# A change to a kernel

A Trainium2 kernel in raw Bass. Each change is traced through the code before it is run; then its result is given, and at the end why.

## The inputs

From the reference program:

~~~python
D_MODEL = 1024
BATCH = 1
SEQ = 128
DEPTH = 2
DEC_BATCH = 1
DEC_SEQ = 256
PAST_LEN = 128
GRID_W = 64
MOD_CHUNKS = 6
EPS = 1e-6
POOL_WIDTH = D_MODEL // 2
POOL_GROUPS = 4
POOL_GROUP_W = POOL_WIDTH // POOL_GROUPS
POOL_WINDOWS = (2, 4, 8, 16)
N_Q_HEADS = 8
N_KV_HEADS = 2
GQA_GROUP = N_Q_HEADS // N_KV_HEADS
HEAD_DIM = 64
ATTN_WIDTH = N_Q_HEADS * HEAD_DIM
KV_WIDTH = N_KV_HEADS * HEAD_DIM
WINDOW = 128
BLOCK = 128
ROPE_BASE = 10000.0
ATTN_SCALE = HEAD_DIM ** -0.5
SSD_HEADS = 16
SSD_HEADDIM = 64
SSD_INNER = SSD_HEADS * SSD_HEADDIM
SSD_GROUPS = 2
HEADS_PER_GROUP = SSD_HEADS // SSD_GROUPS
D_STATE = 128
CONV_W = 5
CHUNK = 128
CONV_CH = SSD_INNER + 2 * SSD_GROUPS * D_STATE
N_BRANCH = 3
D_FF = 4 * D_MODEL
IN_SIZES = (POOL_WIDTH, ATTN_WIDTH, KV_WIDTH, KV_WIDTH, SSD_INNER, CONV_CH, 2 * SSD_HEADS, N_BRANCH * D_MODEL)
IN_COLS = sum(IN_SIZES)
kernel_name = "hybrid_pool_swa_ssd_prefix_dit_step"
~~~

The reference program's inputs, by name, type and shape:

~~~text
x_prompt: float32 [1, 128, 1024]
x_sample: float32 [1, 256, 1024]
cache_k: float32 [1, 2, 128, 2, 64]
cache_v: float32 [1, 2, 128, 2, 64]
state_ssd: float32 [1, 2, 2, 16, 64, 128]
c: float32 [1, 1024]
c_ctx: float32 [1024]
w_mod: float32 [2, 1024, 6144]
b_mod: float32 [2, 6144]
norm1_g: float32 [2, 1024]
norm2_g: float32 [2, 1024]
w_in: float32 [2, 1024, 6944]
pool_w: float32 [2, 4, 128, 128]
pool_scale: float32 [2, 512]
w_pool_o: float32 [2, 512, 1024]
q_norm_g: float32 [2, 64]
k_norm_g: float32 [2, 64]
attn_sink: float32 [2, 8]
w_attn_o: float32 [2, 512, 1024]
conv_w: float32 [2, 5, 1536]
conv_b: float32 [2, 1536]
dt_bias: float32 [2, 2, 16]
a_log: float32 [2, 2, 16]
d_skip: float32 [2, 16]
ssd_norm_g: float32 [2, 1024]
w_ssd_o: float32 [2, 1024, 1024]
w_out: float32 [2, 1024, 1024]
w_mlp1: float32 [2, 1024, 4096]
w_mlp2: float32 [2, 4096, 1024]
~~~

## The kernel

This version passes the check below. Parts that the changes do not touch are left out, as marked.

~~~python
from contextlib import ExitStack
import numpy as np
import concourse.bass as bass
from concourse import mybir
F32 = mybir.dt.float32
F32R = mybir.dt.float32r
ALU = mybir.AluOpType
ACT = mybir.ActivationFunctionType
AX_X = mybir.AxisListType.X
P = 128
D = 1024
KT = D // P
DEPTH = 2
CTX = 128
LAT = 256
T = CTX + LAT
TT = T // P
EPS = 1e-6
HD = 64
NQ, NKV = 8, 2
NQK = NQ + NKV
# ... lines 22 to 25 left out
SH = 16
HG = 8
# ... lines 28 to 37 left out
CVW = CTX + 2 + LAT
PPW = 8 + CTX + 8 + LAT + 8
SEG = ((0, CTX), (CTX, T))
STEPS_OF = {"mod1": 1, "mod2": 1, "kvd": 3, "q": 3, "z": 3}
# ... lines 42 to 47 stand in the diff
LATE_AFTER = {6 + 4 * e: e for e in range(LATE)}
# ... lines 49 to 78 left out
        fill = [u for name, n in POOL_FILL + SSD_FILL for u in run(l, name, n)]
# ... lines 80 to 88 left out
ORDER = unit_order()
UNIT = {u: n for n, u in enumerate(ORDER)}
# ... lines 91 to 95 left out
RAW = 8
# ... lines 97 to 99 left out
for _n, (_l, _name, _i) in enumerate(ORDER):
    STEP_ENDS.append((STEP_ENDS[-1] if _n else 0) + STEPS_OF.get(_name, 2))
    _loads[_n % RAW] += 32 if _name == "kvd" else 16
    LOADS.append(_loads[_n % RAW])
# ... lines 104 to 109 stand in the diff
    def claim(tile, among=(0, 1, 2, 3)):
# ... lines 111 to 114 left out
        used[b] = tile
# ... lines 116 to 138 left out
        fill = [(name, i) for name, n in POOL_FILL for i in range(n)]
# ... lines 140 to 143 left out
GATES = {"gpa": 0, "gpb": 1, "gaa": 2, "gab": 3, "gsa": 4, "gsb": 5}
GATED = {"poa": 0, "pob": 1, "aoa": 2, "aob": 3, "so": 4}
# ... lines 146 to 152 stand in the diff
CONST_FIRST = CONST["upper"][0]
def constants():
    out = np.zeros((P, CONST_COLS), np.float32)
    r = np.arange(P)
    def put(name, value):
        a, b = CONST[name]
        out[:value.shape[0], a:b] = value.reshape(value.shape[0], -1)
# ... lines 160 to 167 left out
    rope = np.zeros((P, 2, 2, HD), np.float32)
    for t in range(2):
        pos = t * P + r
        for half, at in enumerate((pos // GRID_W, pos % GRID_W)):
# ... lines 172 to 176 left out
    edge = np.zeros((P, 4, 2, 8), np.float32)
    for g, w in enumerate(WINDOWS):
        for i in range(8):
            edge[:, g, 0, i] = w / (min(i + w // 2, CTX) - max(i - w // 2, 0))
            at = CTX - 8 + i
            edge[:, g, 1, i] = w / (min(at + w // 2, CTX) - max(at - w // 2, 0))
    put("edge", edge)
# ... lines 184 to 192 stand in the diff
                  norm2_g, w_in, pool_w, pool_scale, w_pool_o, q_norm_g, k_norm_g, attn_sink, w_attn_o, conv_w,
                  conv_b, dt_bias, a_log, d_skip, ssd_norm_g, w_ssd_o, w_out, w_mlp1, w_mlp2,
                  y_prompt, y_sample, new_k, new_v, new_state):
    def rows(w):
# ... lines 197 to 215 left out
    with ExitStack() as ctx:
        def sb(name, shape, dt=F32):
            return ctx.enter_context(nc.sbuf_tensor(name, shape, dt))
        def sb_two_types(name, name_r, shape):
            offset = (nc.sbuf_base + 31) // 32 * 32
            return sb(name, shape), nc.alloc_sbuf_tensor_at(name_r, shape, F32R, offset=offset)
        def sem(name):
            return ctx.enter_context(nc.semaphore(name))
        slots = [sb_two_types(f"raw{i}", f"wlo{i}", [P, 1024]) for i in range(RAW)]
        raw, wlo = [r[:] for r, _ in slots], [w[:] for _, w in slots]
        whi = sb("whi", [P, WS, 1024], F32R)
        xT = sb("xT", [P, KT, T])
        def rows_of(name):
# ... lines 229 to 235 stand in the diff
        blo += [lo[:] for _, lo in gate2_blo]
        arena_g = sb("arena_g", [P, 4 * T + KT * T])
        arena_s = sb("arena_s", [P, 7680])
# ... lines 239 to 247 left out
        tb = sb("tb", [P, 4, 392])
        rows_a = sb("rows_a", [100, P])
        rows_b = sb("rows_b", [48, P])
# ... lines 251 to 258 left out
        dts = sb("dts", [P, 14, TT * 2 * SH])
        small = sb("small", [P, 112])
        bank = [ctx.enter_context(nc.psum_tensor(f"bank{i}", [P, 512], F32)) for i in range(4)]
        seg_ps = ctx.enter_context(nc.psum_tensor("seg_ps", [P, 2, 512], F32))
        y_ps = ctx.enter_context(nc.psum_tensor("y_ps", [P, 2, 512], F32))
        aux = y_ps[:, 1, :]
        ybank = y_ps[:, 0, :]
        def const(name):
            a, b = CONST[name]
            return cst[:, a:b]
        ident, upper, lower, ones = const("ident"), const("upper"), const("lower"), const("ones")
# ... lines 270 to 277 stand in the diff
        crow = arena_s[0:16, 0:P]
        modrows = {(0, 1): arena_s[:, 3072:3584]}
        for at in ((0, 0), (1, 0), (1, 1)):
# ... lines 281 to 288 left out
        hot = const("hot")
# ... lines 290 to 295 left out
        ew = arena_s[:, 0:2048].rearrange("p (b h i) -> p b h i", b=2, h=HG)
# ... lines 297 to 307 left out
        cpad = arena_s[:, 6544:6544 + 2 * CPW].rearrange("p (j t) -> p j t", j=2)
# ... lines 309 to 321 stand in the diff
            return (pcol[:, 0:60].rearrange("p (w j) -> p w j", w=CONV_W), pcol[:, 60:72], pcol[:, 72:80], pcol[:, 80:88],
                    pcol[:, 88:92], pcol[:, 92:100], pcol[:, 100:148])
# ... lines 324 to 329 stand in the diff
        yhalf = small[:, 100:106]
# ... lines 331 to 334 left out
        raw_loaded = [sem(f"raw_loaded{i}") for i in range(RAW)]
        hi_ready, lo_ready, gemm_step = sem("hi_ready"), sem("lo_ready"), sem("gemm_step")
# ... lines 337 to 347 left out
        qkv_ready, qksq_ready, qkn_ready, qkrot_ready = (sem("qkv_ready"), sem("qksq_ready"), sem("qkn_ready"),
                                                         sem("qkrot_ready"))
        qkT_done, qkT_ready = sem("qkT_done"), sem("qkT_ready")
        scores_ready, nbias_ready, probs_exp, sexp_ready, probs_ready = (sem("scores_ready"), sem("nbias_ready"),
                                                            sem("probs_exp"), sem("sexp_ready"), sem("probs_ready"))
# ... lines 353 to 355 left out
        cpad_ready, conv_ready, silu_ready, xtm_done, xtm_ready = (sem("cpad_ready"), sem("conv_ready"),
# ... lines 357 to 373 stand in the diff
        gate_ready, gated_ready, merged_step, merged_full, m_hi, m_ready = (sem("gate_ready"), sem("gated_ready"),
# ... lines 375 to 391 left out
        def step_end(l, name, i, m=None):
            u = UNIT[l, name, i]
            return STEP_ENDS[u] if m is None else STEP_ENDS[u] - STEPS_OF.get(name, 2) + m + 1
# ... lines 395 to 425 left out
        def tm_cols(i):
            return slice(i * P, (i + 1) * P)
        CV = ((0, P), (CTX + 2, CTX + 2 + P), (CTX + 2 + P, CVW))
        @block.sync
        def _(sp):
            sp.dma_start(xbuf[:, 0, :], x_prompt.rearrange("b s d -> (b s) d")).then_inc(x_loaded, 16)
            sp.dma_start(xbuf[:, 1:3, :], x_sample.rearrange("b (t s) d -> s (b t) d", s=P)).then_inc(x_loaded, 16)
            sp.dma_start(cst[:, 0:CONST_FIRST], consts[:, 0:CONST_FIRST]).then_inc(const_loaded, 16)
            sp.dma_start(crow[0:8, :], c_ctx.rearrange("(r p) -> r p", p=P)).then_inc(cond_loaded, 16)
            sp.dma_start(crow[8:16, :], c.rearrange("b (r p) -> (b r) p", p=P)).then_inc(cond_loaded, 16)
            def issue(l, name, i, src, width):
                u = UNIT[l, name, i]
                nk = src.shape[0] // P
                if u >= RAW:
# ... lines 440 to 445 stand in the diff
                issue(l, name, i, w[k0:k0 + 512, c0:c0 + 256], 256)
            def mod(l, name, i):
                wide(l, name, i, w_mod_r, l * D + (i % 4) * 256, (i // 4 + (4 if name == "mod2" else 0)) * 512)
            def columns_in(l):
                if l:
                    sp.wait_ge(pcol_ready, l)
# ... lines 452 to 476 left out
            for l in range(DEPTH):
# ... lines 478 to 528 left out
                def store_states(g):
                    for e in range(2):
                        sp.wait_ge(state_staged, (l * 2 + g) * 2 + e + 1)
# ... lines 532 to 536 left out
                for r, (load, name, i) in enumerate(rounds):
                    load(name, i)
                    if r == 0:
# ... lines 540 to 545 stand in the diff
                        (gate_unit if name in GATES else out_unit)(name, i)
                        first_mod2("fill", fills.index((name, i)))
                    if name == "gaa":
                        sp.wait_ge(pmix_done, l * 4 + 4)
                        sp.wait_ge(conv_ready, l * 12 + 12)
                        load_states(0)
                    if name == "aob":
                        store_states(0)
                        sp.wait_ge(state_out, (l * 2 + 1) * 32)
# ... lines 555 to 608 left out
        def _(pe):
# ... lines 610 to 623 left out
            for l in range(DEPTH):
# ... lines 625 to 760 left out
                def x_transposes(j):
                    pe.wait_ge(silu_ready, l * 12 + j + 1)
                    if j == 0:
                        pe.wait_ge(qkv_ready, l * 6 + 6)
                    if j >= 2:
                        pe.wait_ge(xtm_ready, l * 10 + j - 1)
                    src = tb[:, 2 + j % 2, 0:CVW] if j < 8 else bc_cm[:, j - 8, :]
# ... lines 768 to 776 stand in the diff
                        if n >= 2:
# ... lines 778 to 780 left out
                        for i in range(4):
                            src = qk[:, n, tm_cols(i)] if n < TT else kdup[:, i, tm_cols(n - TT)]
                            ins = nc.tensor.transpose(qkT_at[n][:, tm_cols(i)], src, ident)
                        ins.then_inc(qkT_done, 1)
# ... lines 785 to 790 stand in the diff
                    if name == "xbc":
                        qk_transposes({7: (0, 1), 9: (2, 3), 10: (4,)}.get(i, ()))
                def scores(i):
                    t, hp = PAIRS[i]
                    a, b = (384, 512) if t == 0 else (0, 384)
                    if i >= 1:
                        pe.wait_ge(probs_exp, l * 24 + 2 * i)
                    for h in range(2):
                        part = slice(64 * h, 64 * h + 64)
                        ins = nc.tensor.matmul(seg_ps[:, h, 0:b - a], qT[part, hp, tm_cols(t)], kT[part, hp // 2, a:b],
                                               start=True, stop=t == 0)
                    if t:
                        at = P if t == 1 else 0
# ... lines 804 to 835 left out
                def fill(n=1, between=None):
                    for _ in range(n):
                        name, i = fillers[filled[0]]
                        filled[0] += 1
                        if name in GATES:
                            gemm_cm(name, i, ahi, alo, 4 * (i % 2), i % 2 == 0, i % 2 == 1, between=between)
                            continue
                        if name == "poa" and i == 0:
                            pe.wait_ge(pmix_ready, l * 4 + 4)
                        if name == "aoa" and i == 0:
                            pe.wait_ge(attn_ready, l * 12 + 12)
                        gemm_cm(name, i, bhi, blo, 4 if name[0] == "a" else 0, True, True, between=between)
# ... lines 848 to 858 left out
                for i in range(12):
                    fill(between=lambda: half_way(i))
# ... lines 861 to 894 stand in the diff
                        pe.wait_ge(attn_ready, l * 12 + 12)
                    if t or g:
                        pe.wait_ge(y_free, (l * 2 + g) * 3 + t)
                    for h in range(HG):
                        ins = nc.tensor.matmul(ybank[:, h * 64:h * 64 + 64], ew[:, (g + t) % 2, h, :],
                                               xbuf[:, t, (g * HG + h) * 64:(g * HG + h) * 64 + 64], start=h == 0, stop=h == 7,
                                               skip_group_check=True)
                    ins.then_inc(ydiag_done, 1)
                for g in range(2):
                    def state_sum(n, t):
                        single(g, n)
                        pe.wait_ge(dtxd_ready, (l * 2 + g) * 4 + n - 2)
                        nc.tensor.matmul(aux, b_tm[:, t, tm_cols(g)], dtxd[:, n - 3, :], start=True, stop=True).then_inc(aux_done, 1)
# ... lines 908 to 919 left out
                    def yoff(n, t, e, s):
                        single(g, n)
                        a, b = CV[t]
                        nc.tensor.matmul(aux, bc_cm[:, 2 + g, a:b], st[:, s, :], start=True, stop=True).then_inc(aux_done, 1)
                    def inner_products():
                        single(g, 0)
                        for t, (a, b) in enumerate(CV):
                            ins = nc.tensor.matmul(aux[:, tm_cols(t)], bc_cm[:, g, a:b], bc_cm[:, 2 + g, a:b], start=True, stop=True,
                                                   skip_group_check=True)
                        ins.then_inc(aux_done, 1)
                    slot = SSD_SLOTS[g]
                    if g:
# ... lines 932 to 958 stand in the diff
                    fill(slot[5])
                    fill(slot[8])
# ... lines 961 to 974 left out
                        mod_columns(0, 1)
# ... lines 976 to 982 stand in the diff
                for k in range(KT):
# ... lines 984 to 1042 left out
        def _(act):
# ... lines 1044 to 1058 left out
            for l in range(DEPTH):
# ... lines 1060 to 1062 left out
                def done(name, i, m=None, of=l):
                    act.wait_ge(gemm_step, step_end(of, name, i, m))
# ... lines 1065 to 1164 left out
                def first_tap(b):
                    for j in (2 * b, 2 * b + 1):
# ... lines 1167 to 1171 left out
                        nc.scalar.activation(tb[:, 2 + j % 2, 0:CVW], cpad[:, j % 2, 0:CVW], ACT.Identity, bias=convb[:, j:j + 1],
                                             scale=convw[:, 0, j:j + 1]).then_inc(tap_ready, 1)
# ... lines 1174 to 1178 left out
                def x_copies(b):
                    for j in (2 * b, 2 * b + 1):
# ... lines 1181 to 1183 left out
                        nc.scalar.copy(dst, src).then_inc(xtm_ready, 1)
                def pool_in(b):
                    ahead("pool", 2 * b + 1)
                    for m in range(2):
# ... lines 1188 to 1191 left out
                        nc.scalar.copy(pu[:, g, 16 + CTX:16 + T], src[:, CTX:T]).then_inc(pu_ready, 1)
                def kdup_rows():
                    act.wait_ge(qkrot_ready, l + 1)
                    act.wait_ge(param_loaded, (l + 1) * 9 * 16)
                    for n, src in enumerate((qk[:, 1, 512:640], qk[:, 2, 512:640], kvc[:, 0, :], qk[:, 0, 512:640])):
# ... lines 1197 to 1202 stand in the diff
                        if n < TT:
                            dst, src = qT[:, :, tm_cols(n)], qkT_at[n].rearrange("p (h t) -> p h t", h=4)
                        else:
                            dst, src = kT[:, n - TT, :], qkT_at[n]
                        nc.scalar.copy(dst, src).then_inc(qkT_ready, 1)
                if l == 0:
                    act.wait_ge(rest_loaded, 16)
                    for n, name in enumerate(("ident", "mask1", "mask2")):
                        nc.scalar.copy(mask_r[:, n, :], const(name)).then_inc(tri_ready, 1)
# ... lines 1212 to 1214 left out
                nc.scalar.activation(rsq, ssq, ACT.Sqrt, bias=eps, scale=1.0 / HD).then_inc(qkroot_ready, 1)
                for b in range(6):
# ... lines 1217 to 1222 stand in the diff
                        pool_in(0)
# ... lines 1224 to 1265 left out
                def fill(n=1, between=None):
                    for _ in range(n):
                        name, i = filler[filled[0]]
                        filled[0] += 1
                        ahead(name, i)
                        if between:
                            between()
                        if name in GATES and i % 2 == 1:
                            gate_rows(name, i)
                fill()
                prob_exp(0)
                for i in range(12):
# ... lines 1278 to 1280 left out
                    nc.scalar.copy(probT[:, :, 0:n * P], y_ps[:, :, 0:n * P]).then_inc(pT_ready, 1)
                    if i < 11:
# ... lines 1283 to 1311 stand in the diff
                    return signal
                for g in range(2):
                    def keep(n, dst, signal, value):
                        evac(g, n, dst, signal)
                        act.wait_ge(signal, value)
# ... lines 1317 to 1335 stand in the diff
                    for t in range(TT):
                        i = 3 * n + t
# ... lines 1338 to 1417 left out
        def _(dve):
# ... lines 1419 to 1431 left out
            def link(ins):
                linked[0] += 1
                ins.then_inc(dve_link, 1)
                dve.wait_ge(dve_link, linked[0])
# ... lines 1436 to 1445 left out
            for l in range(DEPTH):
# ... lines 1447 to 1450 left out
                def done(name, i, m=None):
                    dve.wait_ge(gemm_step, step_end(l, name, i, m))
# ... lines 1453 to 1598 left out
                def qk_rope():
                    qkh = qk.rearrange("p t (h d) -> p t h d", d=HD)
                    rt = rtmp.rearrange("p t (h d) -> p t h d", d=HD)
                    for t in (1, 2):
# ... lines 1603 to 1606 left out
                        for j in range(2):
                            half = s[:, :, j, :].unsqueeze(1).to_broadcast([P, NQK, 2, 16])
# ... lines 1609 to 1615 left out
                def softplus():
                    dve.wait_ge(kvd_ready, (l + 1) * TT)
                    by_t = lambda v: v.rearrange("p (t h) -> p t h", t=TT)
                    wide = lambda v: v.unsqueeze(1).to_broadcast([P, TT, 2 * SH])
                    nc.vector.tensor_tensor(by_t(dtv), by_t(dtr), wide(dtb), ALU.add).then_inc(dt_step, 1)
                    dve.wait_ge(dt_step, l * 4 + 1)
                    nc.vector.scalar_tensor_tensor(dta, dtv, -1.0, dtv, ALU.mult, ALU.max).then_inc(dt_step, 1)
                    dve.wait_ge(dt_act, l * 4 + 1)
                    nc.vector.tensor_scalar(dtw, dte, 1.0, None, ALU.add).then_inc(dt_step, 1)
# ... lines 1625 to 1627 left out
                    link(nc.vector.reciprocal(dtd, dtd))
                    dve.wait_ge(dt_act, l * 4 + 3)
                    link(nc.vector.tensor_tensor(dtl, dtl, dtd, ALU.mult))
# ... lines 1631 to 1645 stand in the diff
                qk_norm()
# ... lines 1647 to 1692 left out
                def fill(n=1, between=None):
                    for _ in range(n):
                        name, i = filler[filled[0]]
                        filled[0] += 1
                        ahead(name, i)
                        if between and name not in GATED:
                            between()
                        if name not in GATED:
                            continue
                        half, attn = name[2] == "b", name[0] == "a"
                        for m in range(2):
                            k = 4 * half + 2 * i + m
                            at = 8 * attn + k
                            done(name, i, m)
                            gated(k, at, (l, name, 2 * i + m), mtmp if attn else merged[:, k, :], gate[k % 4] if attn else merged[:, k, :])
                            if attn:
                                dve.wait_ge(gated_ready, l * 24 + at + 1)
                                link(nc.vector.tensor_tensor(merged[:, k, :], merged[:, k, :], mtmp, ALU.add))
                            if m == 0 and between:
                                between()
# ... lines 1713 to 1722 left out
                for i in range(12):
# ... lines 1724 to 1732 left out
                    if i == 1 or i == 3:
# ... lines 1734 to 1758 stand in the diff
                def skip_columns(g):
                    diag = tb[:, 3, 0:T].rearrange("p (t n) -> p t n", t=TT)
                    link(nc.vector.tensor_tensor(diag, cbs[:], ident.unsqueeze(1).to_broadcast([P, TT, P]), ALU.mult))
                    link(nc.vector.tensor_reduce(cb_diag[:], diag, AX_X, ALU.add))
                    back = dta.rearrange("p (t e h) -> p t e h", t=TT, e=2)[:, :, 1, g * 8:g * 8 + 8]
                    link(nc.vector.tensor_tensor(skips[:, g], back, cb_diag[:].unsqueeze(2).to_broadcast([P, TT, HG]), ALU.mult))
# ... lines 1765 to 1771 stand in the diff
                def next_state(g, n, t, e, src, dst):
# ... lines 1773 to 1775 left out
                    nc.vector.tensor_tensor(st[:, dst, :], st[:, dst, :], aux, ALU.add).then_inc(aux_free, 1)
                def y_diag(g, t):
                    cols = slice(g * 512, g * 512 + 512)
                    dve.wait_ge(xd_ready, (l * 2 + g) * 3 + t + 1)
                    dve.wait_ge(ydiag_done, (l * 2 + g) * 3 + t + 1)
                    dve.wait_ge(dtxd_ready, (l * 2 + g) * 4 + (4, 2, 1)[t])
                    nc.vector.tensor_tensor(xbuf[:, t, cols], dtx[:, (g + t) % 2, :], ybank, ALU.add).then_inc(y_free, 1)
                    dve.wait_ge(y_free, (l * 2 + g) * 3 + t + 1)
# ... lines 1784 to 1789 left out
                for g in range(2):
                    def take_products():
# ... lines 1792 to 1794 left out
                        nc.vector.tensor_copy(cbs[:], aux[:, 0:T].rearrange("p (t n) -> p t n", t=TT)).then_inc(aux_free, 1)
                        dve.wait_ge(aux_free, (l * 2 + g) * 11 + 1)
                    slot = SSD_SLOTS[g]
# ... lines 1798 to 1804 left out
                    fill(slot[1])
                    weigh(g, 0)
                    fill(slot[2])
                    pick(g, 1)
                    next_state(g, 3, 2, 1, 1, 3)
                    weigh(g, 1)
                    fill(slot[3])
                    next_state(g, 4, 1, 0, 0, 2)
                    y_diag(g, 0)
                    fill(slot[4])
                    y_diag(g, 1)
# ... lines 1816 to 1938 left out
        def _(pool):
            pool_links = [0]
            def link(ins):
                pool_links[0] += 1
                ins.then_inc(pool_link, 1)
                pool.wait_ge(pool_link, pool_links[0])
# ... lines 1945 to 1957 left out
            for l in range(DEPTH):
                for g in range(4):
# ... lines 1960 to 1971 left out
                    for a, b in ((8, 8 + CTX), (16 + CTX, 16 + T)):
# ... lines 1973 to 1986 stand in the diff
                                                   xbuf[:, t, g * 512:g * 512 + 512].rearrange("p (h d) -> p h d", d=HD),
                                                   values.unsqueeze(2).to_broadcast([P, HG, HD]), ALU.mult)
                def skip_rows(g, t):
# ... lines 1990 to 1992 left out
                    if n >= 2:
                        pool.wait_ge(y_free, l * 6 + n - 1)
                    weighted(dtx[:, n % 2, :], skips[:, g, t, :], g, t).then_inc(xd_ready, 1)
                for g in range(2):
# ... lines 1997 to 2016 stand in the diff
                if l + 1 < DEPTH:
# ... lines 2018 to 2037 left out
~~~

## The check

Each version is built for the chip and then run in the instruction-level simulator with its race detector on. The run must end, and the outputs must be finite and agree with the reference within bounds. A version can fail by a data race, a semaphore race, a deadlock, NaN or inf, wrong values, a read of memory that it has not written, or a refusal by the build. The simulator fills memory that was never written with NaN and refuses most reads of bytes that still belong to an earlier tile.

## Change 1, to the kernel above

~~~diff
--- before.py
+++ after.py
@@ -42,6 +42,9 @@
 POOL_FILL = (("gpa", 4), ("gpb", 4), ("poa", 2), ("pob", 2))
 SSD_FILL = (("gaa", 4), ("aoa", 2), ("gab", 4), ("aob", 2), ("gsa", 4), ("gsb", 2))
 SSD_SLOTS = ((1, 1, 1, 1, 1, 1, 1, 1, 1), (1, 1, 1, 1, 1, 1, 1, 1, 0))
+FILLS = [(name, i) for name, n in POOL_FILL + SSD_FILL for i in range(n)]
+ROWS_AFTER = (11, 14, 16, 18, 23, 25)
+SUMS_AFTER = ("xbc", 4)
 MOD_GAP = 4
 MOD_START = 4
 LATE = 12
@@ -104,6 +107,7 @@
     if _name[0:3] != "mod":
         SPLIT.append(_n)
 SPLIT_AT = {u: n for n, u in enumerate(SPLIT)}
+ROWS_AT = {UNIT[(l,) + FILLS[f]] + RAW: (l, n) for l in range(DEPTH) for n, f in enumerate(ROWS_AFTER)}
 def tile_banks():
     banks, used = {}, {0: None, 1: None, 2: None, 3: None}
     lru = [0, 1, 2, 3]
@@ -146,7 +150,7 @@
 CONST = {}
 _c = 0
 for _name, _n in (("ident", P), ("ones", P), ("comb", 16), ("eps", 1), ("upper", P), ("lower", P), ("mask1", P), ("mask2", P),
-                  ("rope", 2 * 2 * HD), ("edge", 4 * 16), ("slot", 10), ("hot", 63), ("after", P)):
+                  ("rope", 2 * 2 * HD), ("edge", 4 * 16), ("hot", 63), ("after", P)):
     CONST[_name] = (_c, _c + _n)
     _c += _n
 CONST_COLS = _c
@@ -184,9 +188,6 @@
     put("after", (r[:, None] > r[None, :]).astype(np.float32))
     put("eps", np.full((P, 1), EPS, np.float32))
     put("hot", np.tile(np.eye(1, 63, 31, dtype=np.float32), (P, 1)))
-    kinds = np.zeros((6, 8), np.float32)
-    kinds[:, 0:4] = ((1, -1, -1, 1), (0, 1, 0, -1), (0, 0, 1, 1), (1, 1, 0, 0), (1, 1, 0, 0), (0, 0, 1, 1))
-    put("slot", np.concatenate([kinds[:, r % 32 // 4].T, (r[:, None] % 4 == np.arange(4)[None, :]).astype(np.float32)], 1))
     put("comb", np.tile(np.kron(np.eye(8), [[1, 0], [0, 1], [1, 0], [0, 1]]), (4, 1)).astype(np.float32))
     return out
 def backbone_step(nc, consts, x_prompt, x_sample, cache_k, cache_v, state_ssd, c, c_ctx, w_mod, b_mod, norm1_g,
@@ -229,7 +230,8 @@
             t = sb(name, [P, KT, T + 2], F32R)
             return t, [t[:, k, 0:T] for k in range(KT)]
         (ahi_all, ahi), (alo_all, alo) = rows_of("ahi"), rows_of("alo")
-        bhi_all, blo_low = sb("bhi", [P, KT, T], F32R), sb("blo", [P, 4, T], F32R)
+        ahead_rows, bhi_all = sb_two_types("ahead_rows", "bhi", [P, KT, T])
+        back_rows, blo_low = sb_two_types("back_rows", "blo", [P, 4, T])
         bhi, blo = [bhi_all[:, k, :] for k in range(KT)], [blo_low[:, k, :] for k in range(4)]
         gate2_blo = [sb_two_types(f"gate2_{k}", f"blo{k}", [P, T]) for k in range(4, 8)]
         gate2 = [g[:] for g, _ in gate2_blo]
@@ -270,8 +272,6 @@
         rope = const("rope").rearrange("p (t s d) -> p t s d", t=2, s=2)
         edge = const("edge").rearrange("p (g e i) -> p g e i", g=4, e=2)
         comb, eps = const("comb"), const("eps")
-        hi_part, full_part, keep_row, unit_row, keep_col, unit_col = (const("slot")[:, i:i + 1] for i in range(6))
-        own_head = const("slot")[:, 6:10]
         backward = const("after").bitcast(mybir.dt.int32)
         tri = (upper, lower)
         qkT_at = (ybank, aux, ybank, aux, ybank)
@@ -309,13 +309,9 @@
         mtmp = tb[:, 2, 0:T]
         rstd2 = arena_s[:, 0:T]
         sq_sum = arena_g[:, 0:T]
-        acs_hi = bhi_all[:, 2:4, :].rearrange("p k t -> p (k t)")
-        acs_col = bhi_all[:, 2:4, :].rearrange("p k t -> p (k t)").rearrange("p (i n) -> p i n", n=P)
-        acs_row = bhi_all[:, 0:2, :].rearrange("p k t -> p (k t)")
-        adt_slots = tb[:].rearrange("p a b -> p (a b)")[:, 0:6 * P]
-        acs_part = tb[:].rearrange("p a b -> p (a b)")[:, 0:6 * P]
-        log_slots = tb[:].rearrange("p a b -> p (a b)")[:, 6 * P:12 * P]
-        spread = blo_low[:].rearrange("p k t -> p (k t)")[:, 0:8 * P].rearrange("p (b h i) -> p b h i", b=2, h=4)
+        to_rows = (ahead_rows[:].rearrange("p k t -> p (k t)")[:, 0:HG * P],
+                   back_rows[:].rearrange("p k t -> p (k t)")[:, 0:HG * P])
+        acs_dram = nc.dram_tensor("acs_rows", (DEPTH, 2, TT * SH, P), F32).ap()
         ytmp = tb[:].rearrange("p a b -> p (a b)")[:, 0:512]
         def columns(l):
             pcol = pcols[:, l, :]
@@ -324,6 +320,13 @@
         qg, kg, sink = bcast[:, 0:64], bcast[:, 64:128], bcast[:, 128:136]
         dtb, alog, dskip = bcast[:, 136:168], bcast[:, 168:200], bcast[:, 200:216]
         (dtr, dtv, dta, dte, dtw, dtl, dtm, dtd, dtf, adt, acs, eac, etot, wdec) = [dts[:, i] for i in range(14)]
+        acs_total, total, lead = dts[:, 10:12].rearrange("p i n -> p (i n)"), eac, dtv
+        def by_dir(v, e):
+            return v.rearrange("p (e t h) -> p e t h", e=2, t=TT)[:, e]
+        def by_tile(v, e):
+            return v.rearrange("p (t e h) -> p t e h", t=TT, e=2)[:, :, e, :]
+        def head_at(t, e, g):
+            return e * TT * SH + t * SH + g * HG
         nsink, nmax, nbias, sadd, sexp = (small[:, 0:8], small[:, 8:10], small[:, 10:12], small[:, 12:14],
                                           small[:, 14:16])
         den, rden, ysum, yrs = small[:, 16:18], small[:, 18:20], small[:, 20:23], small[:, 24:27]
@@ -357,17 +360,17 @@
                                                    sem("silu_ready"), sem("xtm_done"), sem("xtm_ready"))
         pu_ready, pooled_ready, pmix_done, pmix_hi, pmix_ready = (sem("pu_ready"), sem("pooled_ready"),
                                                    sem("pmix_done"), sem("pmix_hi"), sem("pmix_ready"))
-        acsT_done, acsT_ready, rows_ready, spread_ready = (sem("acsT_done"), sem("acsT_ready"), sem("rows_ready"),
-                                                           sem("spread_ready"))
+        rows_ready, rows_stored, lead_ready, total_used = (sem("rows_ready"), sem("rows_stored"), sem("lead_ready"),
+                                                           sem("total_used"))
+        to_loaded = [sem(f"to_loaded{e}") for e in range(2)]
         dt_step, dt_act, adt_ready, cum_done, acs_ready, rem_ready, decay_ready, wdec_ready = (
             sem("dt_step"), sem("dt_act"), sem("adt_ready"), sem("cum_done"), sem("acs_ready"), sem("rem_ready"),
             sem("decay_ready"), sem("wdec_ready"))
         aux_done, aux_free = sem("aux_done"), sem("aux_free")
         skip_ready, dtxd_ready, xd_ready = sem("skip_ready"), sem("dtxd_ready"), sem("xd_ready")
         st_ready = sem("st_ready")
-        seg_taken = sem("seg_taken")
-        seg_done, exp_ready, w_ready, ydiag_done, y_free = (sem("seg_done"), sem("exp_ready"), sem("w_ready"),
-                                                            sem("ydiag_done"), sem("y_free"))
+        ahead_exp, back_exp, picked, w_ready, ydiag_done, y_free = (sem("ahead_exp"), sem("back_exp"), sem("picked"),
+                                                                    sem("w_ready"), sem("ydiag_done"), sem("y_free"))
         state_loaded, state_staged, state_out = sem("state_loaded"), sem("state_staged"), sem("state_out")
         zs_ready, yz_ready, ysq_ready, yn_ready, ytrans, ssd_hi, ssd_ready = (sem("zs_ready"), sem("yz_ready"),
                           sem("ysq_ready"), sem("yn_ready"), sem("ytrans"), sem("ssd_hi"), sem("ssd_ready"))
@@ -440,6 +443,19 @@
                     sp.wait_ge(gemm_step, STEP_ENDS[u - RAW])
                 sp.dma_start(raw[u % RAW].rearrange("p (k n) -> p k n", k=1024 // width)[:, 0:nk, 0:src.shape[1]],
                              src.rearrange("(k p) n -> p k n", p=P)).then_inc(raw_loaded[u % RAW], 16)
+                if u in ROWS_AT:
+                    load_rows(*ROWS_AT[u])
+            def load_rows(l, n):
+                g, t = n // TT, n % TT
+                if n == 0:
+                    sp.wait_ge(rows_stored, (l + 1) * 32)
+                    sp.wait_ge(gemm_step, step_end(l, "pob", 1))
+                for e, used in enumerate((ahead_exp, picked)):
+                    if n:
+                        sp.wait_ge(used, l * 6 + n)
+                    src = acs_dram[l, e, t * SH + g * HG:t * SH + g * HG + HG, :]
+                    sp.dma_start(to_rows[e], src.rearrange("(o h) i -> o (h i)", o=1).to_broadcast([P, HG * P]))\
+                        .then_inc(to_loaded[e], 16)
             def wide(l, name, i, w, k0, c0):
                 issue(l, name, i, w[k0:k0 + 256, c0:c0 + 512], 512)
             def tall(l, name, i, w, k0, c0):
@@ -540,6 +556,9 @@
                         sp.wait_ge(qkn_ready, l + 1)
                         sp.dma_start(new_k_r[l * P:l * P + P, :], qk[:, 0, 512:640]).then_inc(kv_out, 16)
                         sp.dma_start(new_v_r[l * P:l * P + P, :], val[:, 0, :]).then_inc(kv_out, 16)
+                        sp.wait_ge(rows_ready, l + 1)
+                        for e, src in enumerate((rows_a[0:TT * SH, :], rows_b[:])):
+                            sp.dma_start(acs_dram[l, e], src).then_inc(rows_stored, 16)
                 fills = [(name, i) for name, n in POOL_FILL + SSD_FILL for i in range(n)]
                 for name, n in SSD_FILL:
                     for i in range(name == "gaa", n):
@@ -768,9 +787,22 @@
                     for t, (a, b) in enumerate(CV):
                         ins = nc.tensor.transpose(seg_ps[:, j % 2, tm_cols(t)], src[:, a:b], ident)
                     ins.then_inc(xtm_done, 1)
+                def decay_sums():
+                    pe.wait_ge(adt_ready, l + 1)
+                    pe.wait_ge(qkv_ready, l * 6 + 6)
+                    for e in range(2):
+                        nc.tensor.matmul(ybank[0:TT * SH, e * P:e * P + P], adt[:, e * TT * SH:(e + 1) * TT * SH], tri[e], start=True,
+                                         stop=True, skip_group_check=True)
+                    for e in range(2):
+                        a = 2 * P + e * TT * SH
+                        nc.tensor.matmul(ybank[:, a:a + TT * SH], tri[e], adt[:, e * TT * SH:(e + 1) * TT * SH], start=True, stop=True,
+                                         skip_group_check=True)
+                    nc.tensor.matmul(ybank[:, 2 * P + 96:2 * P + 192], ones, adt, start=True, stop=True, skip_group_check=True)\
+                        .then_inc(cum_done, 1)
                 def qk_transposes(tiles):
                     for n in tiles:
                         if n == 0:
+                            pe.wait_ge(acs_ready, l + 1)
                             pe.wait_ge(qkrot_ready, l + 1)
                             if l:
                                 pe.wait_ge(modc_ready, l * 2 + 2)
@@ -785,6 +817,8 @@
                 for name, i in IN_ORDER:
                     gemm_cm(name, i, ahi, alo, 4 * (i % 2), i % 2 == 0, i % 2 == 1)
                     first_mod2(name, i)
+                    if (name, i) == SUMS_AFTER:
+                        decay_sums()
                     if name == "xbc" and i >= 2 and i % 2:
                         x_transposes(i - 3)
                         x_transposes(i - 2)
@@ -861,34 +895,10 @@
                     prob_transposes(i)
                     if 0 <= i - MIX_ROUND < 4:
                         pool_mix(i - MIX_ROUND)
-                pe.wait_ge(adt_ready, l + 1)
-                pe.wait_ge(probs_exp, l * 24 + 24)
-                for i in range(6):
-                    ins = nc.tensor.matmul(seg_ps[:, i // 4, tm_cols(i % 4)], adt_slots[:, tm_cols(i)], tri[i % 2], start=True, stop=False,
-                                           skip_group_check=True)
-                    ins = nc.tensor.matmul(seg_ps[:, i // 4, tm_cols(i % 4)], log_slots[:, tm_cols(i)], ident, start=False, stop=True,
-                                           skip_group_check=True)
-                ins.then_inc(acsT_done, 1)
                 pv(11)
-                for t in range(TT):
-                    for e in range(2):
-                        at = t * 32 + e * 16
-                        nc.tensor.matmul(aux[:, at:at + 16], tri[e], adt[:, at:at + 16], start=True, stop=True,
-                                         skip_group_check=True)
-                ins = nc.tensor.matmul(aux[:, 96:192], ones, adt, start=True, stop=True, skip_group_check=True)
-                ins.then_inc(cum_done, 1)
                 def single(g, n):
                     if n or g:
                         pe.wait_ge(aux_free, (l * 2 + g) * 11 + n)
-                def seg(g, i):
-                    if i or g:
-                        pe.wait_ge(seg_taken, (l * 2 + g) * 6 + i)
-                    pe.wait_ge(spread_ready, (l * 2 + g) * 6 + i + 1)
-                    for half in range(2):
-                        part = slice(64 * g + 32 * half, 64 * g + 32 * half + 32)
-                        ins = nc.tensor.matmul(seg_ps[:, half, :], acs_row[part, tm_cols(i)],
-                                               spread[part, i % 2].rearrange("p h i -> p (h i)"), start=True, stop=True)
-                    ins.then_inc(seg_done, 1)
                 def ydiag(g, t):
                     pe.wait_ge(w_ready, (l * 2 + g) * 3 + t + 1)
                     if t == 0 and g == 0:
@@ -932,27 +942,20 @@
                         fill(slot[0], inner_products)
                     else:
                         fill(slot[0])
-                        pe.wait_ge(decay_ready, l + 1)
                         inner_products()
-                    seg(g, 0)
                     first_mod2("fill", (13, 22)[g])
                     pe.wait_ge(state_loaded, (l * 2 + g + 1) * 32)
                     transposes4(1, stage[:, 1])
-                    seg(g, 1)
                     fill(slot[1])
                     transposes4(2, stage[:, 2])
-                    seg(g, 2)
                     fill(slot[2])
                     ydiag(g, 0)
                     state_sum(3, 2)
-                    seg(g, 3)
                     fill(slot[3])
                     state_sum(4, 1)
                     fill(slot[4])
-                    seg(g, 4)
                     end_state(5, 0)
                     ydiag(g, 1)
-                    seg(g, 5)
                     if g == 0:
                         first_mod2("fill", 17)
                     end_state(6, 1)
@@ -976,7 +979,6 @@
                 for i in range(2, 4):
                     gemm_cm("gsb", i, ahi, alo, 4 * (i % 2), i % 2 == 0, i % 2 == 1)
                 pe.wait_ge(yn_ready, l * TT + TT)
-                pe.wait_ge(seg_taken, (l + 1) * 12)
                 pe.wait_ge(aux_free, (l + 1) * 22)
                 pe.wait_ge(modc_ready, l * 2 + 2)
                 spare = (seg_ps[:, 0, :], seg_ps[:, 1, :], ybank, aux)
@@ -1197,6 +1199,11 @@
                         nc.scalar.copy(kdup[:, n, :].rearrange("p (h a d) -> p h a d", h=2, a=2),
                                        src.rearrange("p (h d) -> p h d", h=2).unsqueeze(2).to_broadcast([P, 2, 2, 64]))\
                             .then_inc(kdup_ready, 1)
+                def decay_copies():
+                    act.wait_ge(cum_done, l + 1)
+                    nc.scalar.copy(rows_a[0:TT * SH, :], ybank[0:TT * SH, 0:P])
+                    nc.scalar.copy(rows_b[:], ybank[0:TT * SH, P:2 * P]).then_inc(rows_ready, 1)
+                    nc.scalar.copy(acs_total, ybank[:, 2 * P:2 * P + 192]).then_inc(acs_ready, 1)
                 def qk_copies(tiles):
                     for n in tiles:
                         act.wait_ge(qkT_done, l * 5 + n + 1)
@@ -1217,6 +1224,8 @@
                     conv_in(b)
                     if b:
                         x_copies(b - 1)
+                    if b == 2:
+                        decay_copies()
                     first_tap(b)
                     qk_copies({3: (0, 1), 4: (2, 3), 5: (4,)}.get(b, ()))
                     if b == 0:
@@ -1283,29 +1292,23 @@
                         prob_exp(i + 1)
                     if 0 <= i - MIX_ROUND < 4:
                         pool_round(i - MIX_ROUND)
-                act.wait_ge(acsT_done, l + 1)
-                done("pob", 1)
-                acsT = seg_ps[:].rearrange("p b n -> p (b n)")[:, 0:6 * P]
-                nc.scalar.copy(acs_hi, acsT).then_inc(acsT_ready, 1)
-                nc.scalar.activation(acs_part, acsT, ACT.Copy, scale=full_part).then_inc(acsT_ready, 1)
                 attn_round(11)
-                act.wait_ge(cum_done, l + 1)
-                nc.scalar.copy(acs, aux[:, 0:96]).then_inc(acs_ready, 1)
-                nc.scalar.activation(eac, aux[:, 0:96], ACT.Exp).then_inc(acs_ready, 1)
-                nc.scalar.activation(etot, aux[:, 96:192], ACT.Exp).then_inc(acs_ready, 1)
                 act.wait_ge(rem_ready, l + 1)
                 nc.scalar.activation(wdec, dtm, ACT.Exp).then_inc(decay_ready, 1)
-                def seg_copy(g, t):
-                    act.wait_ge(seg_done, (l * 2 + g) * 6 + 2 * t + 1)
-                    n = g * 3 + t
-                    if n >= 2:
+                nc.scalar.activation(etot, total, ACT.Exp).then_inc(total_used, 1)
+                act.wait_ge(total_used, l + 1)
+                nc.scalar.activation(eac, acs, ACT.Exp).then_inc(decay_ready, 1)
+                act.wait_ge(lead_ready, l + 1)
+                def row_exp(g, t, e):
+                    n = g * TT + t
+                    act.wait_ge(to_loaded[e], (l * 6 + n + 1) * 16)
+                    if n >= 2 and e == 0:
                         act.wait_ge(ydiag_done, l * 6 + n - 1)
-                    nc.scalar.copy(ew[:, (g + t) % 2].rearrange("p h i -> p (h i)"), seg_ps[:].rearrange("p b n -> p (b n)"))\
-                        .then_inc(seg_taken, 1)
-                def seg_exp(g, t):
-                    act.wait_ge(seg_taken, (l * 2 + g) * 6 + 2 * t + 2)
-                    rows = ew[:, (g + t) % 2].rearrange("p h i -> p (h i)")
-                    nc.scalar.activation(rows, rows, ACT.Exp).then_inc(exp_ready, 1)
+                    for h in range(HG):
+                        row = to_rows[e][:, tm_cols(h)]
+                        a = head_at(t, e, g) + h
+                        ins = nc.scalar.activation(row if e else ew[:, n % 2, h, :], row, ACT.Exp, bias=lead[:, a:a + 1])
+                    ins.then_inc((ahead_exp, back_exp)[e], 1)
                 def evac(g, n, dst, signal):
                     act.wait_ge(aux_done, (l * 2 + g) * 11 + n + 1)
                     nc.scalar.copy(dst, aux).then_inc(signal, 1)
@@ -1317,19 +1320,19 @@
                         act.sem_inc(aux_free, 1)
                     slot = SSD_SLOTS[g]
                     fill(slot[0])
-                    seg_copy(g, 0)
+                    row_exp(g, 0, 0)
                     keep(1, st[:, 0, :], st_ready, (l * 2 + g) * 2 + 1)
-                    seg_exp(g, 0)
+                    row_exp(g, 0, 1)
                     fill(slot[1])
                     keep(2, st[:, 1, :], st_ready, (l * 2 + g) * 2 + 2)
-                    seg_copy(g, 1)
                     fill(slot[2])
-                    seg_exp(g, 1)
+                    row_exp(g, 1, 0)
+                    row_exp(g, 1, 1)
                     fill(slot[3])
                     fill(slot[4])
-                    seg_copy(g, 2)
+                    row_exp(g, 2, 0)
                     keep(5, stage[:, 1, :], state_staged, (l * 2 + g) * 2 + 1)
-                    seg_exp(g, 2)
+                    row_exp(g, 2, 1)
                     keep(6, stage[:, 2, :], state_staged, (l * 2 + g) * 2 + 2)
                     fill(slot[5] + slot[8] + slot[6] + slot[7])
                 def z_squares(n):
@@ -1631,15 +1634,18 @@
                     link(nc.vector.tensor_tensor(dtl, dtl, dtm, ALU.add))
                     link(nc.vector.tensor_tensor(dtl, dtl, dte, ALU.mult))
                     link(nc.vector.scalar_tensor_tensor(dta, dtv, 0.0, dtl, ALU.max, ALU.add))
-                    link(nc.vector.scalar_tensor_tensor(by_t(adt), by_t(dta), -1.0, wide(dtf[:, 0:32]), ALU.mult, ALU.mult))
+                    for e in range(2):
+                        ins = nc.vector.scalar_tensor_tensor(by_dir(adt, e), by_tile(dta, e), -1.0, dtf[:, e * SH:e * SH + SH].unsqueeze(1)
+                                                             .to_broadcast([P, TT, SH]), ALU.mult, ALU.mult)
+                    ins.then_inc(adt_ready, 1)
                     nc.vector.tensor_scalar(dtm, dta, 1.2e-38, None, ALU.max).then_inc(dt_step, 1)
-                def slot_columns():
-                    nc.vector.memset(log_slots, 0.0)
-                    each = lambda v, n: v.rearrange("p (i h) -> p i h", h=4).unsqueeze(2).to_broadcast([P, 24, n, 4])
-                    link(nc.vector.tensor_copy(adt_slots.rearrange("p (i s h) -> p i s h", s=8, h=4), each(adt, 8)))
+                def decay_columns():
                     dve.wait_ge(dt_act, l * 4 + 4)
-                    nc.vector.tensor_scalar(log_slots.rearrange("p (i s h) -> p i s h", s=8, h=4)[:, :, 2:4, :], each(dtw, 2), -1.0,
-                                            None, ALU.mult).then_inc(adt_ready, 1)
+                    dve.wait_ge(acs_ready, l + 1)
+                    nc.vector.tensor_tensor(dtm, total, acs, ALU.subtract).then_inc(rem_ready, 1)
+                    for e in range(2):
+                        ins = nc.vector.tensor_tensor(by_dir(lead, e), by_tile(dtw, e), by_dir(acs, e), ALU.subtract)
+                    ins.then_inc(lead_ready, 1)
                 softplus()
                 ahead("q", 3)
                 ahead("xbc", 0)
@@ -1734,25 +1740,20 @@
                         pooled(2 + i // 2)
                     if i >= 7:
                         fill()
-                    if i == 10:
-                        slot_columns()
-                dve.wait_ge(acsT_ready, l * 2 + 2)
-                link(nc.vector.scalar_tensor_tensor(acs_row, acs_hi.bitcast(F32), hi_part, acs_part, ALU.mult, ALU.add))
-                nc.vector.tensor_scalar(acs_hi, acs_row.bitcast(F32), keep_col, unit_col, ALU.mult, ALU.add).then_inc(rows_ready, 1)
-                dve.wait_ge(rows_ready, l * 2 + 1)
-                nc.vector.tensor_scalar(acs_row, acs_row.bitcast(F32), keep_row, unit_row, ALU.mult, ALU.add).then_inc(rows_ready, 1)
+                    if i == 3:
+                        decay_columns()
                 attn_rest(11)
-                dve.wait_ge(acs_ready, l * 3 + 3)
-                nc.vector.tensor_tensor(dtm, aux[:, 96:192], acs, ALU.subtract).then_inc(rem_ready, 1)
-                dve.wait_ge(decay_ready, l + 1)
-                nc.vector.tensor_tensor(wdec, wdec, dta, ALU.mult).then_inc(wdec_ready, 1)
+                dve.wait_ge(decay_ready, l * 2 + 2)
+                for e in range(2):
+                    ins = nc.vector.tensor_tensor(by_dir(wdec, e), by_dir(wdec, e), by_tile(dta, e), ALU.mult)
+                ins.then_inc(wdec_ready, 1)
                 def pick(g, t):
-                    dve.wait_ge(seg_taken, (l * 2 + g) * 6 + 2 * t + 1)
-                    dve.wait_ge(seg_done, (l * 2 + g) * 6 + 2 * t + 2)
+                    dve.wait_ge(ahead_exp, l * 6 + g * 3 + t + 1)
+                    dve.wait_ge(back_exp, l * 6 + g * 3 + t + 1)
                     nc.vector.copy_predicated(ew[:, (g + t) % 2], backward.unsqueeze(1).to_broadcast([P, HG, P]),
-                                              seg_ps[:].rearrange("p b (h i) -> p (b h) i", i=P)).then_inc(seg_taken, 1)
+                                              to_rows[1].rearrange("p (h i) -> p h i", i=P)).then_inc(picked, 1)
                 def weigh(g, t):
-                    dve.wait_ge(exp_ready, (l * 2 + g) * 3 + t + 1)
+                    dve.wait_ge(picked, l * 6 + g * 3 + t + 1)
                     rows = ew[:, (g + t) % 2]
                     nc.vector.tensor_tensor(rows, rows, cbs[:, t, :].unsqueeze(1).to_broadcast([P, HG, P]), ALU.mult)\
                         .then_inc(w_ready, 1)
@@ -1765,7 +1766,7 @@
                     nc.vector.tensor_tensor(skips[:, g], skips[:, g], dskip[:, g * 8:g * 8 + 8].unsqueeze(1)
                                             .to_broadcast([P, TT, HG]), ALU.add).then_inc(skip_ready, 1)
                 def per_head(values, t, e, g):
-                    a = t * 32 + e * 16 + g * 8
+                    a = head_at(t, e, g)
                     return values[:, a:a + 8].unsqueeze(2).to_broadcast([P, HG, HD])
                 def heads(rows):
                     return rows.rearrange("p (h d) -> p h d", d=HD)
@@ -1973,14 +1974,6 @@
                         ends = s[:, a:b].rearrange("p (e i) -> p e i", i=8)[:, ::(b - a) // 8 - 1, :]
                         ins = nc.gpsimd.tensor_tensor(ends, ends, edge[:, g], ALU.mult)
                     ins.then_inc(pwin_ready, 1)
-                def spread_rows(g, i):
-                    if i >= 2 or g:
-                        pool.wait_ge(seg_done, (l * 2 + g) * 6 + i - 1)
-                    nc.gpsimd.tensor_tensor(spread[:, i % 2], acs_col[:, i, :].bitcast(F32).unsqueeze(1).to_broadcast([P, 4, P]),
-                                            own_head.unsqueeze(2).to_broadcast([P, 4, P]), ALU.mult).then_inc(spread_ready, 1)
-                pool.wait_ge(rows_ready, l * 2 + 2)
-                spread_rows(0, 0)
-                spread_rows(0, 1)
                 pool.wait_ge(wdec_ready, l + 1)
                 def weighted(dst, values, g, t):
                     return nc.gpsimd.tensor_tensor(dst.rearrange("p (h d) -> p h d", d=HD),
@@ -1997,20 +1990,13 @@
                     def to_end(buf, t, e, n):
                         if n is not None:
                             pool.wait_ge(aux_done, (l * 2 + g) * 11 + n)
-                        a = t * 32 + e * 16 + g * 8
+                        a = head_at(t, e, g)
                         weighted(dtxd[:, buf, :], wdec[:, a:a + 8], g, t).then_inc(dtxd_ready, 1)
-                    if g:
-                        spread_rows(g, 0)
-                        spread_rows(g, 1)
-                    spread_rows(g, 2)
                     to_end(0, 2, 1, None if g == 0 else -11 + 6)
                     to_end(1, 1, 0, None if g == 0 else -11 + 7)
-                    spread_rows(g, 3)
                     skip_rows(g, 0)
                     skip_rows(g, 1)
-                    spread_rows(g, 4)
                     to_end(0, 0, 0, 4)
-                    spread_rows(g, 5)
                     to_end(1, 0, 1, 5)
                     skip_rows(g, 2)
                 square_sum(l, 1)
~~~

### Trace

1. Hunks, in order.
- Constants: `FILLS`, `ROWS_AFTER`, `SUMS_AFTER` and `ROWS_AT` are added; "slot" goes.
- SBUF: `bhi` and `blo` gain F32 aliases `ahead_rows` and `back_rows`. `to_rows` is 1024 columns of each. DRAM `acs_rows` is new.
- `dts`: `acs_total` = slots 10:12, `total` = `eac`, `lead` = `dtv`, and some layouts become (e t h).
- Semaphores: `rows_ready` is recounted; `rows_stored`, `lead_ready`, `total_used`, `to_loaded[2]`, `ahead_exp`, `back_exp` and `picked` are new.
- SP: `load_rows` runs inside `issue`, and two stores of `rows_a`/`rows_b` are added.
- PE: `decay_sums` goes into `ybank` after xbc 4; `seg` and the slot transposes are removed.
- ACT: `decay_copies` and `row_exp` replace `seg_copy` and `seg_exp`.
- DVE: `decay_columns`; `pick` copies from SBUF; `weigh` waits on `picked`.
- Pool: `spread_rows` is removed.

2. PSUM extents in `decay_sums`. Rows use columns 0:256 on 48 partitions, column sums 256:352, totals 352:448, all within 512. Each matmul has `start=True` and disjoint columns, with nothing accumulated later, so the bit clearing that the Trainium skill (PSUM) describes loses no data. ACT reads 0:256 and 256:448 after `cum_done`. `qk_transposes` for n == 0 waits `acs_ready, l + 1` before reusing `ybank`. Closed.

3. The `dts` overlay. `acs_total` writes 192 columns into slots 10 and 11. DVE reads `total` and `acs` into `dtm` and increments `rem_ready`. ACT waits for that, forms `wdec`, then `etot` from `total`, waits `total_used`, and only then overwrites `eac`. `lead` overwrites `dtv` after `dt_act, l * 4 + 4`. `decay_ready` receives two per layer and DVE waits `l * 2 + 2`. Closed by `act.wait_ge(total_used, l + 1)`.

4. Layout. `head_at` gives e*48 + t*16 + g*8, the same as `by_dir`. A row load takes `acs_dram[l, e, t*16+g*8 : +8]`, matching matmul output rows e: t*16 + h. For g=1, t=2 that is rows 40 to 47 of 48. Agrees.

5. Arithmetic. Row i plus bias at partition j gives acs_i + log dt_j - acs_j, as the old slots did. Question: can the unselected triangle overflow? The old code selected before Exp; now Exp runs on both triangles, where the unselected side is positive and may be large. `copy_predicated` overwrites ahead's wrong triangle and leaves back's uncopied, so no inf would pass into `ew` after the pick. Whether Exp itself reaches inf depends on the drawn `a_log` and `dt_bias`, which are not printed. Possible, not certain.

6. DRAM round trip. SP stores after `rows_ready, l + 1`, and `load_rows` n=0 waits `rows_stored` at (l+1)*32, the full count of both stores. The Trainium skill (DMA) says only the full count proves landing; here it is waited. Overwriting `bhi`/`blo` waits for step_end of pob 1, and the later aoa units are gemms on `bhi` and `blo`. Question: do these still need their halves? `gemm_cm(name, i, bhi, blo, 4 if name[0] == "a" else 0, ...)` makes attention use k 4 to 7, columns from 1536 on. The row aliases cover columns 0:1024 of k 0 to 3. Disjoint; closed.

7. `load_rows` reuse. n > 0 waits `ahead_exp` and `picked` at l*6+n. Ahead exp n is the last reader of `to_rows[0]`, and pick n the last of `to_rows[1]`. Memory reuse is ordered. What remains is where SP meets these waits, as SP is one in-order stream.

8. Fill numbering: gpa 0-3, gpb 4-7, poa 8-9, pob 10-11, gaa 12-15, aoa 16-17, gab 18-21, aob 22-23, gsa 24-27, gsb 28-29. `ROWS_AT` places n at UNIT(fill f) + 8, for f = 11, 14, 16, 18, 23, 25. SP's SSD loop runs `load_states(0)` after gaa 3 (fill 15). After aob 1 (fill 23) it runs `store_states(0)`, which waits `state_staged` at (l*2+0)*2 + e + 1.

9. Question: is the load for n=2 issued before that `store_states(0)`? ACT for g=0 runs `row_exp(g, 2, 0)`, then `keep(5, ..., state_staged, ...)`, then `row_exp(g, 2, 1)`, then `keep(6, ...)`. So the first `state_staged` of the group needs `to_loaded[0]` for n=2. That load must therefore precede `store_states(0)` on SP, at fill 23 or earlier.

10. Layer 0. mod2 units are interleaved with the fills: PE calls `first_mod2("fill", 17)` and `(13, 22)[g]`. With at least one such unit between fill 16 and fill 24, UNIT(fill 16) + 8 is fill 23 or earlier. The load of n=2 goes out first. Its waits `ahead_exp` 2 and `picked` 2 need n=1, issued at fill 14 + 8, at most fill 22. Initial states were requested after fill 15. Layer 0 advances.

11. Layer 1. Are there mod units among its fills? `qk_transposes` in layer 1 waits `modc_ready, l * 2 + 2`, which is 4. Two column sets per layer over two layers make 4, so every mod column set is finished before layer 1's attention, hence before its fills. `modrows` has exactly the keys (0,0), (0,1), (1,0), (1,1). The body of `unit_order` is only partly printed, but PE's order agrees: the SSD part has only `fill(...)` and `first_mod2`, with no z unit between.

12. Then in layer 1 the units are consecutive: 16 + 8 = fill 24, gsa 0. SP issues fill 22 with `load_rows(1, 1)`, then fill 23, and leaves the aob loop for `store_states(0)`. It waits `state_staged` >= (1*2+0)*2+1 = 5, while layer 0 gave 4. ACT waits `to_loaded[0]` >= (6+2+1)*16 = 144. Loads so far are 6 in layer 0 plus n=0 and n=1, 8*16 = 128. The load raising it to 144 sits in `issue` of gsa 0, behind SP's wait. ACT cannot reach keep(5), which would give the fifth increment. The cycle is SP `state_staged` -> ACT `to_loaded[0]` -> SP.

13. Could another path give the fifth increment? Among the printed lines, `state_staged` is incremented only through `keep(5)` and `keep(6)`, both behind that wait on in-order ACT. The cycle does not depend on timing.

14. Remaining places. SP's wait on `rows_ready` stands in the rounds, after the input-projection weights, so it needs no later load. Use of `rows_a`/`rows_b` for next-layer parameters depends on omitted lines. Pool's removed `rows_ready` wait guarded only the removed spread; `wdec_ready` remains. `w_ready` follows `picked`, which follows both Exps.

15. Weighing. Step 12 is a fixed cycle in layer 1, with its only reservation the omitted part of the unit order. The Exp overflow of step 5 depends on unseen data. The forecast is a hang: SP waits in `store_states(0)` of layer 1 while ACT waits for the third row load.

Verdict before the run: it deadlocks (chance of passing: 24 in 100).

### Result

The version produced NaN or inf.

~~~text
NonfiniteError: dt.float32@back_rows_set:[[1536, 128], [1, 128]]_acted has 553 nonfinite elements, 3.375244140625%
~~~

## Trying a fix

Step 5 found it: on `back_rows`, `Exp` covers the unselected triangle, where `acs_i - acs_j` is positive. The 553 nonfinite elements among 128 x 128 arise before `copy_predicated`, so the exponent needs a bound first; `ahead_rows` has the same slip.

~~~diff
--- before.py
+++ after.py
@@ -44,5 +44,5 @@
 SSD_SLOTS = ((1, 1, 1, 1, 1, 1, 1, 1, 1), (1, 1, 1, 1, 1, 1, 1, 1, 0))
 FILLS = [(name, i) for name, n in POOL_FILL + SSD_FILL for i in range(n)]
-ROWS_AFTER = (11, 14, 16, 18, 23, 25)
+ROWS_AFTER = (11, 14, 15, 18, 23, 25)
 SUMS_AFTER = ("xbc", 4)
 MOD_GAP = 4
@@ -364,4 +364,5 @@
                                                            sem("total_used"))
         to_loaded = [sem(f"to_loaded{e}") for e in range(2)]
+        bound_ready = sem("bound_ready")
         dt_step, dt_act, adt_ready, cum_done, acs_ready, rem_ready, decay_ready, wdec_ready = (
             sem("dt_step"), sem("dt_act"), sem("adt_ready"), sem("cum_done"), sem("acs_ready"), sem("rem_ready"),
@@ -1308,5 +1309,11 @@
                         row = to_rows[e][:, tm_cols(h)]
                         a = head_at(t, e, g) + h
-                        ins = nc.scalar.activation(row if e else ew[:, n % 2, h, :], row, ACT.Exp, bias=lead[:, a:a + 1])
+                        ins = nc.scalar.activation(row, row, ACT.Relu, bias=acs[:, a:a + 1], scale=-1.0)
+                    ins.then_inc(bound_ready, 1)
+                    act.wait_ge(bound_ready, (l * 6 + n) * 2 + e + 1)
+                    for h in range(HG):
+                        row = to_rows[e][:, tm_cols(h)]
+                        a = head_at(t, e, g) + h
+                        ins = nc.scalar.activation(row if e else ew[:, n % 2, h, :], row, ACT.Exp, bias=lead[:, a:a + 1], scale=-1.0)
                     ins.then_inc((ahead_exp, back_exp)[e], 1)
                 def evac(g, n, dst, signal):
@@ -1645,5 +1652,5 @@
                     nc.vector.tensor_tensor(dtm, total, acs, ALU.subtract).then_inc(rem_ready, 1)
                     for e in range(2):
-                        ins = nc.vector.tensor_tensor(by_dir(lead, e), by_tile(dtw, e), by_dir(acs, e), ALU.subtract)
+                        ins = nc.vector.tensor_copy(by_dir(lead, e), by_tile(dtw, e))
                     ins.then_inc(lead_ready, 1)
                 softplus()
~~~

`Relu` keeps `acs_j - acs_i` on the selected triangle and gives 0 elsewhere, so `Exp` of log dt minus it never exceeds dt. `bound_ready` orders the two passes, 12 counts a layer. Moving 16 to 15 puts the third row load at fill 23, before the wait of step 12; its own waits need only work up to fill 15. Left-out lines around group 1's stores remain the main risk. Chance of passing: 72 in 100.

The patched version passed the check.

The run confirms finite intermediates and outputs within bounds with all four hunks in; the patched version was not run on a chip. The bound cures the reported fault in `back_rows` and also guards the `Exp` that reads `ahead_rows`, which has the same form but which the message does not name. It gives up the single ACT pass per row load. The move from 16 to 15 was not tested alone, so step 12's hang stays unproven. "at fill 23" holds for layer 1 if its units are consecutive, as step 11 infers; by step 10, layer 0's mod2 units put that load earlier.

## Why change 1 failed

The rule that decides is the check's: inf in the result that an ACT activation writes fails, even where a later selection discards it. It comes from the check and the message. Before the change, `copy_predicated` selected first and `seg_exp` came after, so only decaying triangles met Exp.

By the code a chip is likely unharmed: inf in `ew` is overwritten, inf in `to_rows[1]` is not selected. Not run on a chip.

The trace in hindsight. Step 5 had the right place and left it as "Possible, not certain"; step 15 then ranked it below the hang. Step 5 also wrote that "no inf would pass into `ew` after the pick", which is true but does not settle the check, since ACT's own write to `row` is tested too. The drawn `a_log` and `dt_bias` are unprinted, so the magnitude was a likelihood, but a sum over up to 127 tokens needs only about 0.7 per token.

Step 12's hang was not shown: the run stopped on inf first, in a layer the message does not name. Step 11 inferred consecutive units in layer 1 from `modc_ready` waits, with `unit_order` only partly printed, yet step 12 called the units consecutive and step 13 called the cycle independent of timing. Whether the failing version also hangs there was not run. The patched version lacks that cycle: with 15 in `ROWS_AFTER`, 15 + 8 = 23 puts layer 1's load at the second aob unit, or earlier if other units stand between, and so before `store_states(0)`. Its pass fits the step's reading without proving it.

To carry over. When a change moves Exp ahead of a triangular selection, check the sign and size of the exponent in the half that will be discarded, because the checker tests the whole result of each ACT activation and not only what the selection keeps.
